# A change to a kernel

A Trainium2 kernel in raw Bass. Each change is traced through the code before it is run; then its result is given, and at the end why.

## The inputs

From the reference program:

~~~python
D_MODEL = 2048
BATCH = 1
SEQ = 256
DEPTH = 2
GRID_W = 64
N_MIXERS = 2
HEAD_DIM = 128
A_HEADS = 16
A_KV_HEADS = 4
ROPE_THETA = 10000.0
A_Q_BLOCK = 128
A_QKV_WIDTH = (A_HEADS + 2 * A_KV_HEADS) * HEAD_DIM
B_GROUPS = ((128, 1), (512, 4), (2048, 16))
B_HEADS_PER_GROUP = 8
B_Q_BLOCK = 64
B_WIDTH = len(B_GROUPS) * B_HEADS_PER_GROUP * HEAD_DIM
B_QKV_WIDTH = 3 * B_WIDTH
REL_BUCKETS = 32
REL_MAX_DISTANCE = 1024
D_FF = 5632
CONV_WIDTH = 3
EPS = 1e-6
NEG_INF = -1e30
N_A_LAYERS = (DEPTH + 1) // 2
N_B_LAYERS = DEPTH // 2
N_MIXERS_2 = 4
GROUP_WIDTH = D_MODEL // N_MIXERS_2
MIX_WIDTH = N_MIXERS_2 * GROUP_WIDTH
N_HEADS = GROUP_WIDTH // HEAD_DIM
Q_BLOCK = 128
RMS_EPS = 1e-6
NEG_INF_2 = -1e30
CMP_LEN = 32
CMP_STRIDE = 16
CMP_HIDDEN = HEAD_DIM
SEL_LEN = 64
SEL_TOPN = 16
WINDOW = 512
FORCED_BONUS = 1e6
MLA_Q_RANK = 384
MLA_KV_RANK = 128
MLA_NOPE = 128
MLA_ROPE = 64
MLA_V = 128
IN_WIDTH = sum(width for _, width in IN_SPLITS)
_drawn_inputs = setup_inputs
def setup_inputs(seed=0):
    out = dict(first_inputs(seed))
    for name, value in second_inputs(seed + 1).items():
        if name != "x":
            out[name + "_2"] = value
    return out
def setup_inputs(seed=0):
    import zlib
    import numpy as np
    out = dict(_drawn_inputs(seed))
    spreads = {}
    factors = {'a_q_gain': 8.0,
     'a_k_gain': 8.0,
     'mix_norm': 6.259,
     'conv_b': 3.063,
     'post_norm_g_2': 2.674,
     'nsa_cmp_pos_k_2': 55.004,
     'nsa_cmp_pos_v_2': 7.559,
     'mla_q_norm_g_2': 8.0,
     'mla_kv_norm_g_2': 8.0}
    for name, (base, spread) in spreads.items():
        noise = np.random.default_rng([zlib.crc32(name.encode()), seed]).standard_normal(out[name].shape)
        drawn = base * np.exp(spread * noise) if base else spread * noise
        out[name] = jnp.asarray(drawn.astype(out[name].dtype))
    for name, factor in factors.items():
        out[name] = (out[name] * factor).astype(out[name].dtype)
    return out
~~~

## The kernel

This version passes the check below. Parts that the changes do not touch are left out, as marked.

~~~python
from contextlib import ExitStack
import concourse.bass as bass
import numpy as np
from concourse import mybir
F32 = mybir.dt.float32
F32R = mybir.dt.float32r
ALU = mybir.AluOpType
ACT = mybir.ActivationFunctionType
AX_X = mybir.AxisListType.X
P = 128
TB = 2
S = TB * P
D = 2048
KT = D // P
FF = 5632
FFC = FF // P
# ... lines 17 to 19 left out
RAW = 4
SPLIT = 2
AHEAD = 2
A_HEADS, A_KV = 16, 4
B_HEADS, B_GROUPS = 8, 3
H2 = 4
N_CMP = (S - 32) // 16 + 1
SKEW = P * (2 * S + 1)
# ... lines 28 to 44 left out
        for part in FFN_PARTS:
# ... lines 46 to 65 left out
    for layer in range(2):
        c0 = 0
        for _, width, cgs in PARTS:
# ... lines 69 to 75 left out
def make_core(nc, w, ctx):
# ... lines 77 to 79 left out
    c.u0 = 0
    c.stages = 0
    c.sems = ExitStack()
    def sb(name, shape, dt=F32):
        return ctx.enter_context(nc.sbuf_tensor(name, shape, dt))
    c.bank = [ctx.enter_context(nc.psum_tensor(f"bank{i}", [P, 512], F32)) for i in range(8)]
    c.raw = [sb(f"raw{i}", [P, UNIT]) for i in range(RAW)]
# ... lines 87 to 89 left out
    c.hh = sb("h_high", [P, KT, S], F32R)
    c.hl = sb("h_low", [P, KT, S], F32R)
    c.yh = sb("y_high", [P, KT, S], F32R)
    c.yl = sb("y_low", [P, KT, S], F32R)
# ... lines 94 to 104 stand in the diff
def load_unit(c, sp, u, i=0, per=0, src=None):
    if src is None:
        if u >= len(c.units):
            return
        src = c.units[u]
    k, n = src.shape[1], src.shape[2]
    if u >= RAW:
        sp.wait_ge(c.w_low, u - RAW + 1 + i * per)
    dst = c.raw[u % RAW][:, 0:k * n].rearrange("p (k n) -> p k n", k=k)
    sp.dma_start(dst, src).then_inc(c.arrived[u % RAW], 16)
def split_high(c, act, u, i=0, per=0):
    if u >= len(c.units):
        return
    act.wait_ge(c.arrived[u % RAW], 16 * (u // RAW + 1) + i * (per // RAW * 16))
# ... lines 119 to 121 left out
    act.activation(c.high[u % SPLIT][:, 0:n], c.raw[u % RAW][:, 0:n], ACT.Copy).then_inc(c.w_high, 1)
# ... lines 123 to 132 left out
def load_steps(c, sp, n):
    for j in range(n):
        load_unit(c, sp, c.u0 + j + RAW)
# ... lines 136 to 139 left out
class Chain:
    def __init__(self, eng, sem):
        self.eng, self.sem, self.n = eng, sem, 0
    def link(self, ins):
        self.n += 1
        ins.then_inc(self.sem, 1)
        self.eng.wait_ge(self.sem, self.n)
def stage(c):
    st = ExitStack()
# ... lines 149 to 152 left out
    def sb(name, shape, dt=F32):
        return st.enter_context(c.nc.sbuf_tensor(tag + name, shape, dt))
    before, c.sems = c.sems, ExitStack()
    sems = []
    def end():
        for s in sems:
            c.nc.gpsimd.sem_clear(s)
        before.close()
    def sem(name):
        sems.append(c.sems.enter_context(c.nc.semaphore(tag + name)))
# ... lines 163 to 168 stand in the diff
        gain_rows = sb("gain_rows", [6 * KT, P])
        conv_rows = sb("conv_rows", [2 * FFC, 2, 4, P])
        small_rows = sb("small_rows", [68, 2, P])
        x_loaded, g_loaded, s_loaded, c_loaded, turned = (sem(n) for n in (
            "x_loaded", "gains_loaded", "small_loaded", "conv_loaded", "turned"))
        block = st.enter_context(c.nc.Block())
        @block.sync
        def _(sp):
            sp.dma_start(c.ident[:, :], consts["ident"]).then_inc(g_loaded, 16)
# ... lines 178 to 181 left out
            for u in range(2):
                load_unit(c, sp, u)
# ... lines 184 to 193 left out
            sp.dma_start(c.causal[:, :, :], consts["causal"]).then_inc(x_loaded, 16)
# ... lines 195 to 198 left out
        def _(act):
            for u in range(AHEAD):
                split_high(c, act, u)
        @block.vector
        def _(dve):
            for u in range(AHEAD):
                split_low(c, dve, u)
            dve.wait_ge(turned, 1)
            dve.tensor_copy(c.gain[:, :], c.bank[0][:, 0:6 * KT])
            for i in range(2):
                dve.wait_ge(turned, 2 + i)
                dve.tensor_copy(c.small[i][:, :], c.bank[1 + i][:, 0:68])
            for i in range(2):
                dve.wait_ge(turned, 4 + i)
                dve.tensor_copy(c.conv[i][:, :, :], c.bank[3 + i][:, 0:8 * FFC].rearrange("p (a k) -> p a k", a=4))
# ... lines 214 to 226 left out
def norm_stage(c, gain_col):
    st, sb, sem = stage(c)
    with st:
# ... lines 230 to 232 left out
        scaled, turned, high, own = sem("scaled"), sem("turned"), sem("high"), sem("own")
        block = st.enter_context(c.nc.Block())
        @block.scalar
        def _(act):
            for t in range(TB):
                act.activation(xn[:, t, :], c.x[:, t, :], ACT.Square, accum_out=stat[:, 0, t:t + 1]).then_inc(squared, 1)
            act.wait_ge(inverted, 1)
            act.activation(stat[:, 3, :], stat[:, 2, :], ACT.Sqrt).then_inc(rooted, 1)
            for b in range(8):
                act.wait_ge(turned, b + 1)
                for k in range(2):
                    ins = act.activation(c.hh[:, 2 * b + k, :], c.bank[b][:, k * S:(k + 1) * S], ACT.Copy,
                                         scale=c.gain[:, gain_col + 2 * b + k:gain_col + 2 * b + k + 1])
                ins.then_inc(high, 1)
# ... lines 247 to 263 left out
        def _(pe):
            for b in range(8):
                pe.wait_ge(scaled, 2)
                for k in range(2):
                    for t in range(TB):
                        kt = 2 * b + k
# ... lines 270 to 276 stand in the diff
    with st:
        taken, row_loaded = sem("taken"), sem("row_loaded")
        block = st.enter_context(c.nc.Block())
        def take_group(dve, g):
            dve.wait_ge(c.w_used, u0 + (g + 1) * per_group)
            if row and g == 0:
                dve.wait_ge(row_loaded, 16)
            for t in range(TB):
                take(dve, g, c.bank[2 * (g % 2) + t], t).then_inc(taken, 1)
        @block.sync
# ... lines 287 to 293 stand in the diff
                split_high(c, act, u0 + j + AHEAD)
        @block.vector
        def _(dve):
            for j in range(n):
                split_low(c, dve, u0 + j + AHEAD)
                if j % per_group == 1 and j > per_group:
                    take_group(dve, j // per_group - 1)
            take_group(dve, n_groups - 1)
        @block.tensor
        def _(pe):
            for g in range(n_groups):
                if g >= 2:
                    pe.wait_ge(taken, 2 * (g - 1))
                for q in range(per_group):
                    u = u0 + g * per_group + q
# ... lines 309 to 319 left out
def add_to_x(c):
    def take(dve, g, bank, t):
# ... lines 322 to 324 left out
def h_chunk(c):
    return lambda k: (c.hh[:, k, :], c.hl[:, k, :])
def y_chunk(c):
    return lambda k: (c.yh[:, k, :], c.yl[:, k, :])
def ffn(c, layer):
    norm_stage(c, GAIN_FFN + layer * KT)
    st, sb, sem = stage(c)
    with st:
        cv = sb("cv", [P, 2, 4, S])
        sg = sb("sg", [P, 2, 2, S])
        centred, conv, silu, gated, rounded, lowered, own, taken = (sem(x) for x in (
            "centred", "conv", "silu", "gated", "rounded", "lowered", "own", "taken"))
        block = st.enter_context(c.nc.Block())
        parts = []
        u = c.u0
        for part in FFN_PARTS:
# ... lines 341 to 347 left out
        def _(sp):
            for u0, s0, slabs, _ in parts:
                for j in range(4):
                    load_unit(c, sp, u0 + j + RAW)
                with sp.Fori(0, slabs // 2 - 1) as i:
                    for j in range(4, 12):
                        load_unit(c, sp, u0 + j + RAW, i, 8, columns(i * 2 + (j // 4 + 1), (j % 4) // 2, (j % 2) * 8, s0))
                for j in range(4 * (slabs - 1), 6 * slabs):
                    load_unit(c, sp, u0 + j + RAW)
        @block.scalar
        def _(act):
# ... lines 359 to 365 left out
            def after(j, u0, s0, n0, i=0):
# ... lines 367 to 369 left out
                elif j == 2:
                    act.wait_ge(conv, s0 + n0 + 3 + i)
# ... lines 372 to 391 left out
        def _(dve):
            def after(j, u0, s0, n0, i=0):
                par = n0 % 2
                if j == 1:
                    dve.wait_ge(centred, 4 * (s0 + n0 + 1) + i * 4)
                    for tap, src, dst in ((0, slice(0, S - 1), slice(1, S)), (2, slice(1, S), slice(0, S - 1))):
                        for q in range(4):
# ... lines 399 to 401 left out
                            if tap:
                                dve.wait_ge(own, 4 * (s0 + n0) + q + 1 + i * 4)
                            ins = dve.scalar_tensor_tensor(out=out, in0=v[:, src], scalar=taps[:, tap, bass.ds(i * 2 + ch, 1)],
                                                           in1=out, op0=ALU.mult, op1=ALU.add)
                            if not tap:
                                ins.then_inc(own, 1)
                    ins.then_inc(conv, 1)
# ... lines 409 to 416 left out
            def take(u0, slabs, g):
# ... lines 418 to 423 left out
            dve.sem_inc(conv, 2)
# ... lines 425 to 446 left out
        def _(pe):
            def slab(u0, s0, n0, i=0):
                par = n0 % 2
                pe.wait_ge(conv, s0 + n0 + 1 + i)
# ... lines 451 to 487 left out
    c.u0 = u
def turn_stage(c, jobs):
    st, sb, sem = stage(c)
    with st:
        turned, taken = sem("turned"), sem("taken")
        block = st.enter_context(c.nc.Block())
        @block.tensor
        def _(pe):
            for j, (pieces, dst, factor) in enumerate(jobs):
                if j >= 8:
                    pe.wait_ge(taken, j - 7)
                at = 0
                for piece in pieces:
                    n, wd = piece.shape[0], piece.shape[1]
                    ins = pe.transpose(c.bank[j % 8][0:wd, at:at + n], piece, c.ident[0:n, 0:n])
                    at += n
                ins.then_inc(turned, 1)
        @block.scalar
        def _(act):
            for j, (pieces, dst, factor) in enumerate(jobs):
                act.wait_ge(turned, j + 1)
                n, wd = sum(p.shape[0] for p in pieces), pieces[0].shape[1]
                if factor is None:
                    act.activation(dst, c.bank[j % 8][0:wd, 0:n], ACT.Silu).then_inc(taken, 1)
                else:
                    act.activation(dst, c.bank[j % 8][0:wd, 0:n], ACT.Copy, scale=factor).then_inc(taken, 1)
def head_pieces(p, t_cols, heads):
    return [p[:, t, t_cols + h * P:t_cols + (h + 1) * P] for h in heads for t in range(TB)]
def attention(c, units, joint=False):
    st, sb, sem = stage(c)
# ... lines 518 to 520 left out
    with st:
# ... lines 522 to 528 left out
        scored, masked, exped, weighted, turned, copied, valued, gated, rounded, lowered, joined, own = (sem(x) for x in (
            "scored", "masked", "exped", "weighted", "turned", "copied", "valued", "gated", "rounded", "lowered", "joined", "own"))
        block = st.enter_context(c.nc.Block())
# ... lines 532 to 538 left out
        def _(pe):
            def scores(n):
                for s, seg in enumerate(units[n]["segs"]):
# ... lines 542 to 544 left out
                    for qb in range(TB):
                        pairs = seg["score"](qb)
# ... lines 547 to 583 left out
        def _(dve):
            chain = Chain(dve, own)
            def maxima(n):
# ... lines 587 to 589 left out
                for s, seg in enumerate(units[n]["segs"]):
                    g = n * ns + s
                    dve.wait_ge(scored, g + 1)
                    for qb in range(TB):
                        src = s_bank(g)[:, qb * S:qb * S + seg["keys"]]
                        dst = prob[:, b, s, qb, 0:seg["keys"]]
# ... lines 596 to 606 left out
            def weights(n):
                b = n % 2
                dve.wait_ge(exped, (n + 1) * ns)
# ... lines 610 to 627 left out
            def output(n):
                for s in range(nout):
# ... lines 630 to 633 left out
                    src = o_bank(n, s)[:, 0:S]
                    if units[n]["gate"] is None:
                        dve.tensor_copy(out[:, s, :], src).then_inc(gated, 1)
                    else:
                        dve.tensor_tensor(out[:, s, :], src, units[n]["gate"], ALU.mult).then_inc(gated, 1)
# ... lines 639 to 654 left out
        def _(act):
            def exps(n):
                b = n % 2
                for s, seg in enumerate(units[n]["segs"]):
# ... lines 659 to 667 left out
                    ins.then_inc(exped, 1)
# ... lines 669 to 688 left out
def mixer_a(c, consts):
    nh = A_HEADS + A_KV
    outer = ExitStack()
    with outer:
        qkv = outer.enter_context(c.nc.sbuf_tensor("a_qkv", [P, TB, nh * P + A_KV * P], F32))
        norm_stage(c, GAIN_MIX)
        def take(dve, g, bank, t):
# ... lines 696 to 698 left out
        st, sb, sem = stage(c)
        with st:
            tab = sb("rope_tab", [P, 2, TB, P])
            gains = sb("rope_gain", [P, 2, P])
            tg = sb("rope_tab_gain", [P, 2, 2, TB, P])
            part = sb("part", [P, nh // 2, P])
            stat = sb("stat", [P, TB, 3, nh])
            loaded, summed, rooted, own = sem("loaded"), sem("summed"), sem("rooted"), sem("own")
            block = st.enter_context(c.nc.Block())
            @block.sync
            def _(sp):
                sp.dma_start(tab[:, :, :, :], consts["a_rope"]).then_inc(loaded, 16)
                for i, name in enumerate(("a_q_gain", "a_k_gain")):
                    g = c.w[name]
                    sp.dma_start(gains[:, i, :], g[0:1, :].broadcast_to([P, P])).then_inc(loaded, 16)
# ... lines 714 to 716 left out
            def _(dve):
                chain = Chain(dve, own)
                dve.wait_ge(loaded, 48)
# ... lines 720 to 750 left out
            def _(act):
                for t in range(TB):
                    act.wait_ge(summed, t + 1)
                    act.activation(stat[:, t, 1, :], stat[:, t, 2, :], ACT.Sqrt).then_inc(rooted, 1)
        turn_stage(c, [(head_pieces(qkv, 0, (h, h + 1)), qk_t[:, h:h + 2, :].rearrange("p h q -> p (h q)"),
                        P ** -0.5 if h < A_HEADS else 1.0) for h in range(0, nh, 2)])
        def unit(h):
            kv = A_HEADS + h // (A_HEADS // A_KV)
# ... lines 759 to 764 left out
def bias_stage(c, consts, scratch):
    st, sb, sem = stage(c)
    with st:
# ... lines 768 to 770 left out
        loaded, filled, product, copied, stored = (sem(x) for x in ("loaded", "filled", "product", "copied", "stored"))
        block = st.enter_context(c.nc.Block())
        @block.sync
        def _(sp):
            sp.dma_start(table[0:32, :], c.w["rel_bias"]).then_inc(loaded, 16)
            sp.dma_start(hot[:, :, :], consts["b_hot"]).then_inc(loaded, 16)
            sp.wait_ge(copied, 3)
            sp.dma_start(scratch[0].rearrange("(g h) n -> h g n", g=B_GROUPS), rows[:, :, :]).then_inc(stored, 16)
            sp.wait_ge(stored, 16)
            skewed = bass.AP(scratch[1].tensor, 0, [[SKEW, B_GROUPS * B_HEADS], [2 * S + 1, P], [1, 2 * S]])
            sp.dma_start(skewed, scratch[0].unsqueeze(1).broadcast_to([B_GROUPS * B_HEADS, P, 2 * S])).then_inc(c.skewed, 16)
        @block.vector
        def _(dve):
            dve.memset(table[32:33, :], 1.0).then_inc(filled, 1)
            for g in range(B_GROUPS):
                dve.wait_ge(product, g + 1)
                dve.tensor_copy(rows[:, g, :], c.bank[g][0:B_HEADS, :]).then_inc(copied, 1)
        @block.tensor
        def _(pe):
            pe.wait_ge(loaded, 32)
            pe.wait_ge(filled, 1)
            for g in range(B_GROUPS):
                pe.matmul(c.bank[g][0:B_HEADS, :], table[:, g * B_HEADS:(g + 1) * B_HEADS], hot[:, g, :],
                          start=True, stop=True).then_inc(product, 1)
def b_project(c, scratch, q_t, k_t, v, bias, first_head):
    st, sb, sem = stage(c)
    u0 = c.u0
    slabs = 3 * B_GROUPS
    with st:
        taken, biased = sem("taken"), sem("biased")
        block = st.enter_context(c.nc.Block())
        @block.sync
        def _(sp):
            sp.wait_ge(c.skewed, 16)
            for i in range(2):
                for g in range(B_GROUPS):
                    row = g * B_HEADS + first_head + i
                    for t in range(TB):
                        src = bass.AP(scratch[1].tensor, row * SKEW + S - 1 - t * P, [[2 * S, P], [1, S]])
                        sp.dma_start(bias[:, i, g, t, :], src).then_inc(biased, 16)
            load_steps(c, sp, 2 * slabs)
            sp.wait_ge(biased, 16 * 2 * B_GROUPS * TB)
        @block.scalar
        def _(act):
            def take(m):
# ... lines 816 to 818 left out
                if kind < 2:
                    dst = (q_t, k_t)[kind][:, g, :, :].rearrange("p h q -> p (h q)")
                    act.activation(dst, bank, ACT.Copy, scale=P ** -0.5 if kind == 0 else 1.0).then_inc(taken, 1)
# ... lines 822 to 828 left out
        def _(dve):
            for j in range(2 * slabs):
                split_low(c, dve, u0 + j + AHEAD)
# ... lines 832 to 851 left out
def mixer_b(c, consts, scratch):
    norm_stage(c, GAIN_MIX + KT)
    outer = ExitStack()
    with outer:
        def sb(name, shape):
            return outer.enter_context(c.nc.sbuf_tensor(name, shape, F32))
# ... lines 858 to 871 left out
def broadcast_row(sp, dst, row, sem):
    sp.dma_start(dst, row.unsqueeze(0).broadcast_to([P, row.shape[0]])).then_inc(sem, 16)
def final_norm_stage(c):
    st, sb, sem = stage(c)
    with st:
# ... lines 877 to 879 left out
        loaded, squared, inverted, rooted, own = (sem(x) for x in ("loaded", "squared", "inverted", "rooted", "own"))
        block = st.enter_context(c.nc.Block())
        @block.sync
        def _(sp):
            broadcast_row(sp, g[:, :], c.w["final_norm"], loaded)
        @block.scalar
        def _(act):
            for t in range(TB):
                act.activation(sq[:, t, :], c.x[:, t, :], ACT.Square, accum_out=stat[:, 0, t:t + 1]).then_inc(squared, 1)
            act.wait_ge(inverted, 1)
            act.activation(stat[:, 3, :], stat[:, 2, :], ACT.Sqrt).then_inc(rooted, 1)
        @block.vector
        def _(dve):
            chain = Chain(dve, own)
            dve.wait_ge(squared, 2)
            chain.link(dve.tensor_scalar(stat[:, 1, :], stat[:, 0, :], 1.0 / D, EPS, ALU.mult, ALU.add))
            dve.reciprocal(stat[:, 2, :], stat[:, 1, :]).then_inc(inverted, 1)
            dve.wait_ge(rooted, 1)
            dve.wait_ge(loaded, 16)
# ... lines 899 to 912 stand in the diff
    return [(head_pieces(p, col, (h, h + 1)), both(dst[:, h:h + 2, :]), factor) for h in range(0, heads, 2)]
def rotate(chain, x3, tab, t, heads, width, part):
    dve, hw = chain.eng, width // 2
    for b in range(2):
        o, q = b * hw, (1 - b) * hw
        chain.link(dve.tensor_tensor(part[:, 0:heads, o:o + hw], x3[:, :, q:q + hw],
                                     tab[:, 1, t, o:o + hw].unsqueeze(1).broadcast_to([P, heads, hw]), ALU.mult))
    chain.link(dve.tensor_tensor(x3, x3, tab[:, 0, t, 0:width].unsqueeze(1).broadcast_to([P, heads, width]), ALU.mult))
    chain.link(dve.tensor_tensor(x3, x3, part[:, 0:heads, 0:width], ALU.add))
def stick_breaking(c, q_t, k_t, value, gate_t, strict, out0):
    st, sb, sem = stage(c)
    with st:
        a = sb("sb_a", [P, H2, TB, S])
        r = sb("sb_r", [P, H2, TB, S])
        w_t = sb("sb_w_t", [P, 2, TB, S])
        out = sb("sb_out", [P, 2, S])
        (scored, sized, exped, logged, summed, powered, weighted, turned, copied, valued, gated, rounded, own) = (
            sem(x) for x in ("scored", "sized", "exped", "logged", "summed", "powered", "weighted", "turned",
                             "copied", "valued", "gated", "rounded", "own"))
        block = st.enter_context(c.nc.Block())
# ... lines 933 to 955 left out
        def _(act):
            for h in range(H2):
                act.wait_ge(scored, h + 1)
                act.activation(both(a[:, h, :, :]), c.bank[h][:, :], ACT.Abs).then_inc(sized, 1)
            for h in range(H2):
                act.wait_ge(sized, h + 1)
                act.activation(a[:, h, :, :], a[:, h, :, :], ACT.Exp, scale=-1.0).then_inc(exped, 1)
            for h in range(H2):
                act.wait_ge(exped, h + 1)
                act.activation(a[:, h, :, :], a[:, h, :, :], ACT.Ln, bias=1.0).then_inc(logged, 1)
            for h in range(H2):
                act.wait_ge(summed, h + 1)
                act.activation(r[:, h, :, :], r[:, h, :, :], ACT.Exp).then_inc(powered, 1)
            for h in range(H2):
                act.wait_ge(turned, h + 1)
                act.activation(both(w_t[:, h % 2, :, :]), c.bank[4 + h % 2][:, :], ACT.Copy).then_inc(copied, 1)
                act.wait_ge(gated, h + 1)
                act.activation(c.yh[:, out0 + h, :], out[:, h % 2, :], ACT.Copy).then_inc(rounded, 1)
# ... lines 974 to 979 stand in the diff
                                                    in1=both(a[:, h, :, :]), op0=ALU.max, op1=ALU.add))
                chain.link(dve.tensor_tensor(a[:, h, :, :], a[:, h, :, :], strict[:, 0, :, :], ALU.mult))
                for qb in range(TB):
                    ins = dve.tensor_tensor_scan(r[:, h, qb, ::-1], strict[:, 1, qb, ::-1], a[:, h, qb, ::-1], 0.0,
# ... lines 984 to 986 left out
            for h in range(H2):
                dve.wait_ge(powered, h + 1)
                dve.tensor_tensor(r[:, h, :, :], r[:, h, :, :], strict[:, 0, :, :], ALU.mult).then_inc(weighted, 1)
            for h in range(H2):
# ... lines 991 to 994 left out
def scoped(c, outer, tag):
    def sb(name, shape, dt=F32):
        return outer.enter_context(c.nc.sbuf_tensor(f"{tag}_{name}", shape, dt))
    return sb
def mixer_sb(c, layer, consts):
    with ExitStack() as outer:
# ... lines 1001 to 1048 stand in the diff
                chain.link(dve.tensor_copy(comp[:, i, :], c.bank[2 + i][0:N_CMP, 0:P]))
            k = comp[:, 0:1, :]
            for b in range(2):
                o, q = b * 64, (1 - b) * 64
                chain.link(dve.tensor_tensor(part[0:N_CMP, :, o:o + 64], k[:, :, q:q + 64],
                                             cmp_tab[:, 1:2, o:o + 64], ALU.mult))
            chain.link(dve.tensor_tensor(k, k, cmp_tab[:, 0:1, :], ALU.mult))
            chain.link(dve.tensor_tensor(k, k, part[0:N_CMP, :, :], ALU.add))
# ... lines 1057 to 1068 stand in the diff
        @block.scalar
        def _(act):
# ... lines 1071 to 1077 stand in the diff
        own = sem("own")
        block = st.enter_context(c.nc.Block())
# ... lines 1080 to 1085 stand in the diff
        @block.scalar
# ... lines 1087 to 1092 stand in the diff
        p = sb("p", [P, TB, 1804])
        q_t, gate_t, ks_t = sb("q_t", [P, H2, S]), sb("gate_t", [P, H2, S]), sb("ks_t", [P, 2, S])
        tok_t = sb("tok_t", [P, 2, S])
        branch = sb("branch", [P, TB, 3 * H2])
# ... lines 1097 to 1116 stand in the diff
            if b == 0:
                return base | dict(keys=N_CMP, mask=cmask[:, 0, :, :], keep=cmask[:, 1, :, :],
                                   score=lambda qb: [(q_t[:, h, qb * P:(qb + 1) * P], kc_t[:, :])],
                                   value=lambda kb: comp[:, 1, :])
            v0 = 896 if b == 1 else 1152
# ... lines 1122 to 1141 stand in the diff
                                     op0=ALU.mult, op1=ALU.min).then_inc(sized, 1)
            dve.wait_ge(logged, 1)
            chain.link(dve.tensor_scalar(f[:, 0, :, :], f[:, 0, :, :], -1.0, 0.0, ALU.mult, ALU.max))
            chain.link(dve.tensor_tensor(f[:, 2, :, :], f[:, 0, :, :], f[:, 1, :, :], ALU.add))
            for t in range(TB):
                dve.tensor_copy(forget[:, t, :, :], f[:, 2, t, :].unsqueeze(2).broadcast_to([P, H2, P]))
        @block.scalar
        def _(act):
            act.wait_ge(sized, 1)
            act.activation(f[:, 1, :, :], f[:, 1, :, :], ACT.Exp).then_inc(exped, 1)
            act.wait_ge(exped, 1)
            act.activation(f[:, 1, :, :], f[:, 1, :, :], ACT.Ln, bias=1.0).then_inc(logged, 1)
def mixer_fox(c, layer, consts):
    with ExitStack() as outer:
# ... lines 1156 to 1167 stand in the diff
            return dict(segs=[dict(
                keys=S, mask=c.causal, keep=None, weight=None,
                score=lambda qb: [(q_t[:, h, qb * P:(qb + 1) * P], k_t[:, h, :])]
                + [(forget[:, t, h, :], upper[:, t, :]) for t in range(TB)],
                value=lambda kb: p[:, kb, 1024 + h * P:1024 + (h + 1) * P])], gate=gate_t[:, h, :], out=[8 + h])
        attention(c, [unit(h) for h in range(H2)])
def latent_norm_stage(c, p):
    st, sb, sem = stage(c)
    with st:
        sq = sb("lat_sq", [P, 384])
        stat = sb("lat_stat", [P, 3, TB, 2])
        inverted, rooted, own = sem("inverted"), sem("rooted"), sem("own")
        block = st.enter_context(c.nc.Block())
        spans = ((0, 384), (384, 512))
        @block.vector
        def _(dve):
            chain = Chain(dve, own)
            for t in range(TB):
                for i, (a, b) in enumerate(spans):
                    x = p[:, t, a:b]
                    chain.link(dve.tensor_tensor_reduce(sq[:, 0:b - a], x, x, 1.0, 0.0, ALU.mult, ALU.add, stat[:, 0, t, i:i + 1]))
            for i, (a, b) in enumerate(spans):
# ... lines 1190 to 1192 left out
            for t in range(TB):
                for i, (a, b) in enumerate(spans):
                    dve.tensor_scalar(p[:, t, a:b], p[:, t, a:b], stat[:, 0, t, i:i + 1], None, ALU.mult)
        @block.scalar
# ... lines 1197 to 1216 stand in the diff
                        ins = pe.matmul(c.bank[4 * t + half][:, 0:384], lat_t[:, k, t * P:(t + 1) * P],
                                        w_uq[:, k, half * 384:(half + 1) * 384], start=k == 0, stop=k == 2)
                    ins.then_inc(product, 1)
                for half in range(2):
                    pe.matmul(c.bank[4 * t + 2 + half][:, :], lat_t[:, 3, t * P:(t + 1) * P],
                              w_ukv[:, half * 512:(half + 1) * 512], start=True, stop=True).then_inc(product, 1)
        @block.vector
        def _(dve):
            for t in range(TB):
                for half in range(2):
                    dve.wait_ge(product, 4 * t + half + 1)
                    dve.tensor_copy(q[:, t, half * 384:(half + 1) * 384], c.bank[4 * t + half][:, 0:384])
                for half in range(2):
                    dve.wait_ge(product, 4 * t + 2 + half + 1)
                    dve.tensor_copy(kv[:, t, half * 512:(half + 1) * 512], c.bank[4 * t + 2 + half][:, :])
def mixer_mla(c, layer, consts, small):
    with ExitStack() as outer:
        sb = scoped(c, outer, f"mla{layer}")
# ... lines 1235 to 1250 stand in the diff
        turn_stage(c, [([q[:, t, h * 192:h * 192 + P] for t in range(TB)], q_t[:, h, :], scale) for h in range(H2)]
                   + [([q[:, t, h * 192 + P:(h + 1) * 192] for t in range(TB)], qr_t[:, h, :], scale) for h in range(H2)]
                   + [([kv[:, t, h * 256:h * 256 + P] for t in range(TB)], k_t[:, h, :], 1.0) for h in range(H2)]
                   + [([p[:, t, 512:576] for t in range(TB)], kr_t[:, :], 1.0)])
        def unit(h):
            return dict(segs=[dict(
# ... lines 1257 to 1259 left out
                value=lambda kb: kv[:, kb, h * 256 + P:(h + 1) * 256])], gate=gate_t[:, h, :], out=[12 + h])
        attention(c, [unit(h) for h in range(H2)])
def post_stage(c, layer, o):
    st, sb, sem = stage(c)
    with st:
# ... lines 1265 to 1267 left out
        loaded, squared, inverted, rooted, own = (sem(x) for x in ("loaded", "squared", "inverted", "rooted", "own"))
        block = st.enter_context(c.nc.Block())
        @block.sync
        def _(sp):
            broadcast_row(sp, g[:, :], c.w["post_norm_g_2"][layer], loaded)
        @block.scalar
        def _(act):
            for t in range(TB):
                if t:
                    act.wait_ge(squared, t)
                act.activation(sq[:, :], o[:, t, :], ACT.Square, accum_out=stat[:, 0, t:t + 1]).then_inc(squared, 1)
            act.wait_ge(inverted, 1)
            act.activation(stat[:, 3, :], stat[:, 2, :], ACT.Sqrt).then_inc(rooted, 1)
        @block.vector
        def _(dve):
# ... lines 1283 to 1287 left out
            dve.wait_ge(loaded, 16)
# ... lines 1289 to 1303 left out
def store_stage(c, out):
    st, sb, sem = stage(c)
    with st:
        stored = sem("stored")
        block = st.enter_context(c.nc.Block())
        @block.sync
        def _(sp):
            sp.dma_start(out[0].rearrange("(t p) d -> p t d", p=P), c.x[:, :, :]).then_inc(stored, 16)
            sp.wait_ge(stored, 16)
def build(nc, w, consts, scratch, out, upto=99):
    with ExitStack() as ctx:
# ... lines 1315 to 1321 left out
        c.sems.close()
# ... lines 1323 to 1352 left out
        "strict": np.ascontiguousarray(np.stack([tiled(k < q), tiled(k < q - 1)], 1)),
        "upper": tiled(q <= k),
# ... lines 1355 to 1358 left out
        "cmask": np.ascontiguousarray(np.stack([tiled(np.where(seen, 0.0, NEG)), tiled(seen)], 1)).astype(f),
        "b_hot": hot,
    }
def kernel(**inputs):
# ... lines 1363 to 1365 left out
    arrays, w, consts = {}, {}, {}
# ... lines 1367 to 1369 left out
    for name, a in constants().items():
        arrays[f"const_{name}"] = a
        consts[name] = nc.dram_tensor(f"const_{name}", a.shape, F32, kind="ExternalInput").ap()
    scratch = [nc.dram_tensor(name, shape, F32, kind="Internal").ap() for name, shape in (
# ... lines 1374 to 1378 left out
~~~

## The check

Each version is built for the chip and then run in the instruction-level simulator with its race detector on. The run must end, and the outputs must be finite and agree with the reference within bounds. A version can fail by a data race, a semaphore race, a deadlock, NaN or inf, wrong values, a read of memory that it has not written, or a refusal by the build. The simulator fills memory that was never written with NaN and refuses most reads of bytes that still belong to an earlier tile.

## Change 1, to the kernel above

~~~diff
--- before.py
+++ after.py
@@ -94,11 +94,14 @@
     c.ident = sb("ident", [P, P])
     c.causal = sb("causal", [P, TB, S])
     c.gain = sb("gain", [P, 6 * KT])
-    c.conv = [sb(f"conv{i}", [P, 4, 2 * FFC]) for i in range(2)]
+    c.conv_all = sb("conv", [P, 2 * 4 * 2 * FFC])
+    c.conv = [c.conv_all[:, i * 8 * FFC:(i + 1) * 8 * FFC].rearrange("p (a k) -> p a k", a=4) for i in range(2)]
     c.small = [sb(f"small{i}", [P, 68]) for i in range(2)]
     c.arrived = [ctx.enter_context(nc.semaphore(f"w_arrived{i}")) for i in range(RAW)]
     c.w_high = ctx.enter_context(nc.semaphore("w_high"))
     c.w_low = ctx.enter_context(nc.semaphore("w_low"))
+    c.preloaded = ctx.enter_context(nc.semaphore("preloaded"))
+    c.n_preloads = 0
     c.skewed = ctx.enter_context(nc.semaphore("bias_skewed"))
     c.w_used = ctx.enter_context(nc.semaphore("w_used"))
     return c
@@ -163,6 +166,14 @@
         return sems[-1]
     st.callback(end)
     return st, sb, sem
+def preload(c, sp, pairs):
+    if pairs and c.n_preloads:
+        sp.wait_ge(c.preloaded, 16 * c.n_preloads)
+    for dst, src in pairs:
+        sp.dma_start(dst, src).then_inc(c.preloaded, 16)
+        c.n_preloads += 1
+def await_preloads(c, eng):
+    eng.wait_ge(c.preloaded, 16 * c.n_preloads)
 def setup_stage(c, consts):
     st, sb, sem = stage(c)
     with st:
@@ -270,7 +281,7 @@
                         ins = pe.transpose(c.bank[b][:, k * S + t * P:k * S + (t + 1) * P],
                                            xn[:, t, kt * P:(kt + 1) * P], c.ident[:, :])
                 ins.then_inc(turned, 1)
-def token_product(c, lhs, n_groups, per_group, take, row=None):
+def token_product(c, lhs, n_groups, per_group, take, row=None, ahead=()):
     st, sb, sem = stage(c)
     u0 = c.u0
     n = n_groups * per_group
@@ -287,7 +298,10 @@
         def _(sp):
             if row:
                 broadcast_row(sp, row[0], row[1], row_loaded)
-            load_steps(c, sp, n)
+            for j in range(n):
+                load_unit(c, sp, u0 + j + RAW)
+                if j == n // 4:
+                    preload(c, sp, ahead)
         @block.scalar
         def _(act):
             for j in range(n):
@@ -899,14 +913,14 @@
             for t in range(TB):
                 dve.scalar_tensor_tensor(out=c.x[:, t, :], in0=c.x[:, t, :], scalar=stat[:, 3, t:t + 1], in1=g[:, :],
                                          op0=ALU.mult, op1=ALU.mult)
-def project_part(c, layer, index, p, brow):
+def project_part(c, layer, index, p, brow, ahead=()):
     name, width, groups = PARTS[index]
     first = sum(q[1] for q in PARTS[:index])
     starts = [sum(groups[:g]) for g in range(len(groups))]
     def take(dve, g, bank, t):
         a, b = starts[g], starts[g] + groups[g]
         return dve.tensor_tensor(p[:, t, a:b], bank[:, 0:groups[g]], brow[:, a:b], ALU.add)
-    token_product(c, h_chunk(c), len(groups), 4, take, row=(brow[:, :], c.w["b_in_2"][layer, first:first + width]))
+    token_product(c, h_chunk(c), len(groups), 4, take, row=(brow[:, :], c.w["b_in_2"][layer, first:first + width]), ahead=ahead)
 def both(ap):
     return ap.rearrange("p h q -> p (h q)")
 def head_jobs(p, col, heads, dst, factor):
@@ -974,6 +988,7 @@
         @block.vector
         def _(dve):
             chain = Chain(dve, own)
+            await_preloads(c, dve)
             for h in range(H2):
                 dve.wait_ge(logged, h + 1)
                 chain.link(dve.scalar_tensor_tensor(out=both(a[:, h, :, :]), in0=c.bank[h][:, :], scalar=0.0,
@@ -1001,48 +1016,33 @@
         sb = scoped(c, outer, f"sb{layer}")
         p = sb("p", [P, TB, 2048])
         q_t, k_t, gate_t = sb("q_t", [P, H2, S]), sb("k_t", [P, H2, S]), sb("gate_t", [P, H2, S])
+        strict = sb("strict", [P, 2, TB, S])
         with ExitStack() as inner:
-            project_part(c, layer, 0, p, scoped(c, inner, f"sb{layer}")("brow", [P, 2048]))
-        strict = sb("strict", [P, 2, TB, S])
-        load_consts(c, [(strict[:, :, :, :], consts["strict"])])
+            project_part(c, layer, 0, p, scoped(c, inner, f"sb{layer}")("brow", [P, 2048]),
+                         ahead=[(strict[:, :, :, :], consts["strict"])])
         turn_stage(c, head_jobs(p, 0, H2, q_t, P ** -0.5) + head_jobs(p, 512, H2, k_t, 1.0)
                    + head_jobs(p, 1536, H2, gate_t, None))
         stick_breaking(c, q_t, k_t, lambda h, kb: p[:, kb, 1024 + h * P:1024 + (h + 1) * P], gate_t, strict, 0)
-def load_consts(c, pairs):
-    st, sb, sem = stage(c)
-    with st:
-        loaded = sem("loaded")
+def compress_stage(c, tok_t, small, comp, cmp_tab, w1k, w1v, w1v_rest, w2):
+    st, sb, sem = stage(c)
+    with st:
+        nb = 32 * N_CMP
+        blk = [c.conv_all[:, 0:nb].rearrange("p (j n) -> p j n", n=N_CMP), sb("cmp_blk", [P, 32, N_CMP])]
+        hid = c.conv_all[:, nb:nb + 2 * N_CMP].rearrange("p (i n) -> p i n", i=2)
+        part = c.conv_all[:, nb + 2 * N_CMP:nb + 2 * N_CMP + P].unsqueeze(1)
+        made, product, activated, rest, own = (sem(x) for x in ("made", "product", "activated", "rest", "own"))
         block = st.enter_context(c.nc.Block())
         @block.sync
         def _(sp):
-            for dst, src in pairs:
-                sp.dma_start(dst, src).then_inc(loaded, 16)
-            sp.wait_ge(loaded, 16 * len(pairs))
-def compress_stage(c, layer, tok_t, small, comp, cmp_tab):
-    st, sb, sem = stage(c)
-    with st:
-        w1 = sb("cmp_w1", [P, 32, P])
-        w2 = sb("cmp_w2", [P, 2, P])
-        blk = sb("cmp_blk", [P, 2, 32, N_CMP])
-        hid = sb("cmp_hid", [P, 2, N_CMP])
-        part = sb("cmp_part", [P, 1, P])
-        loaded, loaded1, made, product, activated, own = (sem(x) for x in ("loaded", "loaded1", "made", "product", "activated", "own"))
-        block = st.enter_context(c.nc.Block())
-        @block.sync
-        def _(sp):
-            for i, name in enumerate(("nsa_cmp_w2_k_2", "nsa_cmp_w2_v_2")):
-                sp.dma_start(w2[:, i, :], c.w[name][layer]).then_inc(loaded, 16)
-            for i, name in enumerate(("nsa_cmp_w1_k_2", "nsa_cmp_w1_v_2")):
-                if i:
-                    sp.wait_ge(product, 1)
-                sp.dma_start(w1[:, :, :], c.w[name][layer].rearrange("(j d) m -> d j m", d=P)).then_inc(loaded1, 16)
+            sp.wait_ge(product, 1)
+            sp.dma_start(w1k[:, 0:16, :], w1v_rest).then_inc(rest, 16)
         @block.vector
         def _(dve):
             chain = Chain(dve, own)
             for i in range(2):
                 base = tok_t[:, i, :]
                 src = bass.AP(base.tensor, base.offset, [list(base.ap[0]), [1, 32], [16, N_CMP]])
-                dve.tensor_tensor(blk[:, i, :, :], src, small[:, i * 32:(i + 1) * 32].unsqueeze(2)
+                dve.tensor_tensor(blk[i][:, :, :], src, small[:, i * 32:(i + 1) * 32].unsqueeze(2)
                                   .broadcast_to([P, 32, N_CMP]), ALU.add).then_inc(made, 1)
             for i in range(2):
                 dve.wait_ge(product, 3 + i)
@@ -1057,12 +1057,14 @@
         @block.tensor
         def _(pe):
             pe.wait_ge(made, 2)
+            await_preloads(c, pe)
             for i in range(2):
-                pe.wait_ge(loaded1, 16 * (i + 1))
                 for j in range(32):
-                    ins = pe.matmul(c.bank[i][:, 0:N_CMP], w1[:, j, :], blk[:, i, j, :], start=j == 0, stop=j == 31)
+                    if i == 1 and j == 16:
+                        pe.wait_ge(rest, 16)
+                    w1 = w1v[:, j, :] if i == 1 and j < 16 else w1k[:, j % 16 if i else j, :]
+                    ins = pe.matmul(c.bank[i][:, 0:N_CMP], w1, blk[i][:, j, :], start=j == 0, stop=j == 31)
                 ins.then_inc(product, 1)
-            pe.wait_ge(loaded, 32)
             for i in range(2):
                 pe.wait_ge(activated, i + 1)
                 pe.matmul(c.bank[2 + i][0:N_CMP, 0:P], hid[:, i, :], w2[:, i, :], start=True, stop=True).then_inc(product, 1)
@@ -1071,7 +1073,7 @@
             for i in range(2):
                 act.wait_ge(product, i + 1)
                 act.activation(hid[:, i, :], c.bank[i][:, 0:N_CMP], ACT.Silu).then_inc(activated, 1)
-def rotate_stage(c, tab, jobs, sigmoid=None):
+def rotate_stage(c, tab, jobs, sigmoid=None, ahead=()):
     st, sb, sem = stage(c)
     with st:
         part = sb("rot_part", [P, 4, P])
@@ -1080,6 +1082,7 @@
         @block.vector
         def _(dve):
             chain = Chain(dve, own)
+            await_preloads(c, dve)
             for t in range(TB):
                 for x3, heads, width in jobs:
                     rotate(chain, x3(t), tab, t, heads, width, part)
@@ -1087,6 +1090,9 @@
         def _(act):
             if sigmoid:
                 act.activation(sigmoid[0], sigmoid[1], ACT.Sigmoid)
+        @block.sync
+        def _(sp):
+            preload(c, sp, ahead)
 def mixer_nsa(c, layer, consts, small):
     with ExitStack() as outer:
         sb = scoped(c, outer, f"nsa{layer}")
@@ -1097,20 +1103,27 @@
         comp, kc_t = sb("comp", [N_CMP, 2, P]), sb("kc_t", [P, N_CMP])
         cmask = sb("cmask", [P, 2, TB, N_CMP])
         cmp_tab = sb("cmp_tab", [N_CMP, 2, P])
+        weights = ExitStack()
+        w1k = scoped(c, weights, f"nsa{layer}")("w1k", [P, 32, P])
+        w2 = scoped(c, weights, f"nsa{layer}")("w2", [P, 2, P])
+        tab = scoped(c, weights, f"nsa{layer}")("tab", [P, 2, TB, P])
+        def w1_rows(name):
+            return c.w[name][layer].rearrange("(j d) m -> d j m", d=P)
         with ExitStack() as inner:
-            project_part(c, layer, 1, p, scoped(c, inner, f"nsa{layer}")("brow", [P, 1804]))
-        with ExitStack() as inner:
-            tab = scoped(c, inner, f"nsa{layer}")("tab", [P, 2, TB, P])
-            load_consts(c, [(tab[:, :, :, :], consts["rope"]), (cmask[:, :, :, :], consts["cmask"]),
-                            (cmp_tab[:, :, :], consts["cmp_rope"])])
-            def heads(col, n):
-                return lambda t: p[:, t, col:col + n * P].rearrange("p (h d) -> p h d", d=P)
-            rotate_stage(c, tab, [(heads(0, 4), 4, P), (heads(768, 1), 1, P), (heads(1024, 1), 1, P)],
-                         sigmoid=(branch[:, :, :], p[:, :, 1280:1292]))
+            project_part(c, layer, 1, p, scoped(c, inner, f"nsa{layer}")("brow", [P, 1804]),
+                         ahead=[(tab[:, :, :, :], consts["rope"]), (cmask[:, :, :, :], consts["cmask"]),
+                                (cmp_tab[:, :, :], consts["cmp_rope"]), (w1k[:, :, :], w1_rows("nsa_cmp_w1_k_2")),
+                                (w2[:, 0, :], c.w["nsa_cmp_w2_k_2"][layer]), (w2[:, 1, :], c.w["nsa_cmp_w2_v_2"][layer])])
+        w1v = scoped(c, weights, f"nsa{layer}")("w1v", [P, 16, P])
+        def heads(col, n):
+            return lambda t: p[:, t, col:col + n * P].rearrange("p (h d) -> p h d", d=P)
+        rotate_stage(c, tab, [(heads(0, 4), 4, P), (heads(768, 1), 1, P), (heads(1024, 1), 1, P)],
+                     sigmoid=(branch[:, :, :], p[:, :, 1280:1292]), ahead=[(w1v[:, :, :], w1_rows("nsa_cmp_w1_v_2")[:, 0:16, :])])
         turn_stage(c, head_jobs(p, 0, H2, q_t, P ** -0.5) + head_jobs(p, 1292, H2, gate_t, None)
                    + head_jobs(p, 512, 2, tok_t, 1.0)
                    + [(head_pieces(p, col, (0,)), ks_t[:, i, :], 1.0) for i, col in enumerate((768, 1024))])
-        compress_stage(c, layer, tok_t, small, comp, cmp_tab)
+        compress_stage(c, tok_t, small, comp, cmp_tab, w1k, w1v, w1_rows("nsa_cmp_w1_v_2")[:, 16:32, :], w2)
+        weights.close()
         turn_stage(c, [([comp[:, 0, :]], kc_t[:, :], 1.0)])
         def seg(h, b):
             base = dict(weight=branch[:, :, h * 3 + b], keep=None, mask=c.causal, keys=S)
@@ -1122,20 +1135,16 @@
             return base | dict(score=lambda qb: [(q_t[:, h, qb * P:(qb + 1) * P], ks_t[:, b - 1, :])],
                                value=lambda kb: p[:, kb, v0:v0 + P])
         attention(c, [dict(segs=[seg(h, b) for b in range(3)], gate=gate_t[:, h, :], out=[4 + h]) for h in range(H2)])
-def forget_stage(c, layer, p, forget):
-    st, sb, sem = stage(c)
-    with st:
-        fb = sb("fox_fb", [P, H2])
+def forget_stage(c, p, fb, forget):
+    st, sb, sem = stage(c)
+    with st:
         f = sb("fox_f", [P, 3, TB, H2])
-        loaded, sized, exped, logged, own = (sem(x) for x in ("loaded", "sized", "exped", "logged", "own"))
-        block = st.enter_context(c.nc.Block())
-        @block.sync
-        def _(sp):
-            broadcast_row(sp, fb[:, :], c.w["fox_forget_bias_2"][layer], loaded)
+        sized, exped, logged, own = (sem(x) for x in ("sized", "exped", "logged", "own"))
+        block = st.enter_context(c.nc.Block())
         @block.vector
         def _(dve):
             chain = Chain(dve, own)
-            dve.wait_ge(loaded, 16)
+            await_preloads(c, dve)
             for t in range(TB):
                 chain.link(dve.tensor_tensor(f[:, 0, t, :], p[:, t, 1536:1540], fb[:, :], ALU.add))
             dve.scalar_tensor_tensor(out=f[:, 1, :, :], in0=f[:, 0, :, :], scalar=-1.0, in1=f[:, 0, :, :],
@@ -1156,12 +1165,14 @@
         sb = scoped(c, outer, f"fox{layer}")
         p = sb("p", [P, TB, 2052])
         q_t, k_t, gate_t = sb("q_t", [P, H2, S]), sb("k_t", [P, H2, S]), sb("gate_t", [P, H2, S])
+        upper = sb("upper", [P, TB, S])
+        fb = sb("fb", [P, H2])
         with ExitStack() as inner:
-            project_part(c, layer, 2, p, scoped(c, inner, f"fox{layer}")("brow", [P, 2052]))
-        upper = sb("upper", [P, TB, S])
+            project_part(c, layer, 2, p, scoped(c, inner, f"fox{layer}")("brow", [P, 2052]),
+                         ahead=[(upper[:, :, :], consts["upper"]),
+                                (fb[:, :], c.w["fox_forget_bias_2"][layer].unsqueeze(0).broadcast_to([P, H2]))])
         forget = sb("forget", [P, TB, H2, P])
-        load_consts(c, [(upper[:, :, :], consts["upper"])])
-        forget_stage(c, layer, p, forget)
+        forget_stage(c, p, fb, forget)
         turn_stage(c, head_jobs(p, 0, H2, q_t, P ** -0.5) + head_jobs(p, 512, H2, k_t, 1.0)
                    + head_jobs(p, 1540, H2, gate_t, None))
         def unit(h):
@@ -1197,20 +1208,14 @@
         def _(act):
             act.wait_ge(inverted, 1)
             act.activation(stat[:, 0, :, :], stat[:, 2, :, :], ACT.Sqrt).then_inc(rooted, 1)
-def expand_stage(c, layer, lat_t, q, kv):
-    st, sb, sem = stage(c)
-    with st:
-        w_uq = sb("w_uq", [P, 3, 768])
-        w_ukv = sb("w_ukv", [P, 1024])
-        loaded, product = sem("loaded"), sem("product")
-        block = st.enter_context(c.nc.Block())
-        @block.sync
-        def _(sp):
-            sp.dma_start(w_uq[:, :, :], c.w["mla_w_uq_2"][layer].rearrange("(k p) n -> p k n", p=P)).then_inc(loaded, 16)
-            sp.dma_start(w_ukv[:, :], c.w["mla_w_ukv_2"][layer]).then_inc(loaded, 16)
+def expand_stage(c, lat_t, q, kv, w_uq, w_ukv):
+    st, sb, sem = stage(c)
+    with st:
+        product = sem("product")
+        block = st.enter_context(c.nc.Block())
         @block.tensor
         def _(pe):
-            pe.wait_ge(loaded, 32)
+            await_preloads(c, pe)
             for t in range(TB):
                 for half in range(2):
                     for k in range(3):
@@ -1235,16 +1240,22 @@
         p = sb("p", [P, TB, 1088])
         gate_t, lat_t = sb("gate_t", [P, H2, S]), sb("lat_t", [P, 4, S])
         q, kv = sb("q", [P, TB, 768]), sb("kv", [P, TB, 1024])
+        tab = sb("tab", [P, 2, TB, 64])
+        weights = ExitStack()
+        w_uq = scoped(c, weights, f"mla{layer}")("w_uq", [P, 3, 768])
+        w_ukv = scoped(c, weights, f"mla{layer}")("w_ukv", [P, 1024])
         with ExitStack() as inner:
-            project_part(c, layer, 3, p, scoped(c, inner, f"mla{layer}")("brow", [P, 1088]))
+            project_part(c, layer, 3, p, scoped(c, inner, f"mla{layer}")("brow", [P, 1088]),
+                         ahead=[(tab[:, :, :, :], consts["rope64"]),
+                                (w_uq[:, :, :], c.w["mla_w_uq_2"][layer].rearrange("(k p) n -> p k n", p=P)),
+                                (w_ukv[:, :], c.w["mla_w_ukv_2"][layer])])
         latent_norm_stage(c, p)
         turn_stage(c, head_jobs(p, 576, H2, gate_t, None)
                    + [(head_pieces(p, k * P, (0,)), lat_t[:, k, :], small[:, 64 + k:65 + k]) for k in range(4)])
-        expand_stage(c, layer, lat_t, q, kv)
+        expand_stage(c, lat_t, q, kv, w_uq, w_ukv)
+        weights.close()
         q_t, k_t = sb("q_t", [P, H2, S]), sb("k_t", [P, H2, S])
         qr_t, kr_t = sb("qr_t", [64, H2, S]), sb("kr_t", [64, S])
-        tab = sb("tab", [P, 2, TB, 64])
-        load_consts(c, [(tab[:, :, :, :], consts["rope64"])])
         rotate_stage(c, tab, [(lambda t: q[:, t, :].rearrange("p (h d) -> p h d", d=192)[:, :, P:192], H2, 64),
                               (lambda t: p[:, t, 512:576].unsqueeze(1), 1, 64)])
         scale = 192 ** -0.5
~~~

### Trace

1. Hunks in order.
- make_core: `conv_all` [P, 704] replaces two [P, 4, 88] tensors. `c.conv[i]` becomes a view. New semaphore `preloaded` and count `n_preloads`.
- New helpers `preload` and `await_preloads`.
- token_product and project_part: `ahead`, issued on SP at `j == n // 4`.
- stick_breaking: a DVE wait before `strict` is read.
- mixer_sb: `strict` is allocated before the projection. `load_consts` goes.
- compress_stage: scratch in `conv_all`, weights in `w1k`, `w1v`, `w2`, semaphore `rest`.
- rotate_stage: a DVE wait and an SP preload. mixer_nsa: a `weights` stack.
- forget_stage and mixer_fox: `fb` and `upper` are preloaded.
- expand_stage and mixer_mla: `w_uq`, `w_ukv` and `tab` are preloaded.

2. Are the `conv_all` views right? `8 * FFC` = 8*44 = 352 and 4*88 = 352, so view 0 is columns 0..351 and view 1 is 352..703. The setup copy into `c.conv[i][:, :, :]` has `a=4`, the same shape. The total of 704 floats is 2816 bytes, as before. Indexing is now on an access pattern instead of a tensor. The line that makes `taps` is left out, but three-dimensional indexing of a view, `bass.ds` included, meets the same steps [88, 1].

3. Does the compress scratch fit? `N_CMP` = (256-32)//16+1 = 15 and `nb` = 480. `hid` takes 480..509 and `part` takes 510..637, below 704. The three ranges are disjoint. `part` has shape [P, 1, 128] and is used as `part[0:N_CMP, :, o:o + 64]`, as before. PE, DVE and ACT may all use fp32 SBUF operands, and 4-byte elements start on 4-byte multiples.

4. Does the scratch destroy taps that an FFN still needs? Both layers' `c.conv` are overwritten in the first mixer_nsa. The calls in `build` are left out. The unit list puts `for part in FFN_PARTS` earlier, and only afterwards comes `for layer in range(2)` over `PARTS`. Units are consumed in sequence through `c.u0`, so every FFN unit precedes every unit of sb, nsa, fox and mla. Taps are read only in ffn, hence the bytes are dead by then. The second model has `post_stage` and no convolution stage in the printed text.

5. Do the `preloaded` counts agree? Per layer: sb 1, nsa 6 then 1, fox 2, mla 3, in all 13.
- Layer 0, sb: no wait, one DMA, count 1. stick_breaking waits for 16.
- nsa: SP waits 16, issues six, count 7. rotate_stage's DVE body comes first in the code and waits 112. SP there waits 112 and then issues `w1v`, count 8. compress_stage's PE waits 128.
- fox: SP waits 128, issues two, count 10. forget_stage waits 160.
- mla: SP waits 160, issues three, count 13. expand_stage and rotate_stage wait 208.
- Layer 1 begins with a wait of 208 and ends at 416.

Could part of a later DMA fill an earlier wait? The Trainium skill warns that two DMAs sharing a semaphore can satisfy an intermediate count early. Each wait here is for a whole batch, and the next batch is issued only after SP saw the full previous total. The `w1v` increments can begin only once the value is 112, so they cannot help DVE reach 112.

If the block bodies ran with SP first, DVE would wait 128, which is merely later.

6. Can SP deadlock at the preload? For project_part 0, n = 16 and the preload comes after j = 4. Its wait concerns DMAs already issued, which depend on no compute. Units j = 0..4 are issued before it and j = 5..15 after, each behind its unchanged `w_low` wait. `load_steps` was the same `load_unit(c, sp, c.u0 + j + RAW)` loop as printed. An empty `ahead` issues nothing, so mla's rotate_stage has an idle SP body.

7. Who orders each preloaded buffer for its reader?
- `strict`: the printed reads are on DVE, after the new wait.
- `tab` (nsa), `cmask`, `cmp_tab`: DVE waited 112 in rotate_stage. Their printed readers, `rotate`, the compress rotation and the attention masking, come after it in the same or later blocks.
- `w1k`, `w2`, `w1v`: PE waits 128 before its first matmul.
- `upper`: PE reads it in attention with no wait of its own. forget_stage's DVE waits 160 first, and the completion of that block lies between, as with every cross-stage handoff such as `forget` itself.
- `fb`: DVE, after 160. `w_uq`, `w_ukv`: PE, after 208. `tab` (mla): DVE, after 208.

8. Compress, by hand. i = 0: j = 0..31 read `w1k[:, j, :]` and `blk[0]`. The last matmul increments `product` to 1. SP, waiting for 1, then overwrites `w1k[:, 0:16, :]`. Could that write meet a pending read? The increment is on the engine instruction, and matmuls complete in program order, so all 32 reads are over.

i = 1: j = 0..15 read `w1v`, rows 0..15 of the v weights. At j = 16 PE waits `rest` 16, and j = 16..31 read `w1k[:, 0..15]`, rows 16..31 of v. The wait inside an accumulation group changes nothing: bank 1 keeps start at j = 0 and stop at j = 31. `product` then reaches 2, and the second matmuls give 3 and 4, matching DVE's `3 + i`. `w2` and `hid` keep their indices. `rest` has one producer and its full count is awaited before the block ends.

9. Are buffers freed or reused under a live DMA? `brow` is read only by `take`, inside token_product. `w1v` may take its bytes, but it is allocated after `inner` closes and written in rotate_stage's block, after that stage. The `w1v` DMA may run through turn_stage, where the buffer is still owned by `weights`. PE awaits it before `weights.close()`. In mla, `w_uq` and `w_ukv` are awaited and used in expand_stage before closing. The stacks close last-in first-out: `inner` before `w1v` exists, and each stage before `weights`.

10. Space in nsa. Persistent outside `weights`: `p` 14432, `q_t`, `gate_t`, `ks_t`, `tok_t` 8192, `branch` 96, `comp` 1024, `kc_t` 60, `cmask` 240, `cmp_tab` 1024, in all 25068. `w1k` 16384, `w2` 1024 and `tab` 2048 bring 44524.
- With `brow` 7216: 51740.
- With `w1v` 8192 and `rot_part` 2048: 54764.
- In compress, with `w1v` and `cmp_blk` 1920: 54636.

The fixed base includes the unprinted `UNIT`, so the limit is compared with a passing stage. mixer_a's rope stage holds `qkv` 24576, `rope_tab` 2048, gains 1024, `rope_tab_gain` 4096, `part` 5120 and `stat` 480, plus `qk_t` of 20*256*4 = 20480. `qk_t` is used right after that stage, and its allocation must be in the three lines left out before it. That is 57824, about 3 KiB above the new peak. mla's projection takes near 49.9 KB with `brow`, fox and sb lower.

11. Removed `load_consts`: every printed call is replaced. Lines of mixer_b are left out, so a call there cannot be excluded, but nothing printed shows one. The `fb` source broadcast is the same row as `broadcast_row` gave.

12. Weighing: no certain fault was found. The riskiest access is the overwrite of `w1k[:, 0:16, :]` while compression runs, closed by `sp.wait_ge(product, 1)` before it and `pe.wait_ge(rest, 16)` after it. The reuse of `conv_all` rests on the unit order, and the nsa space on the comparison with mixer_a. The forecast is that the version passes.

Verdict before the run: it passes the check (chance of passing: 86 in 100).

### Result

The version passed the check.

## Why change 1 passed

A near version failed with a semaphore race:

~~~text
SemaphoreRace: DVE (I-21977) waits for semaphore $106 preloaded >= 112, which can be met by SP (I-21429) (incremented it to 64), SP (I-21430) (incremented it to 80), SP (I-21431) (incremented it to 96), SP (I-21432) (incremented it to 112) and also by SP (I-21430) (incremented it to 80), SP (I-21431) (incremented it to 96), SP (I-21432) (incremented it to 112), SP (I-22030) (incremented it to 128): on hardware the wait may pass after either.
~~~

From that version to this one:

~~~diff
--- before.py
+++ after.py
@@ -168,4 +168,6 @@
     return st, sb, sem
 def preload(c, sp, pairs):
+    if pairs and c.n_preloads:
+        sp.wait_ge(c.preloaded, 16 * c.n_preloads)
     for dst, src in pairs:
         sp.dma_start(dst, src).then_inc(c.preloaded, 16)
~~~

The riskiest point is one semaphore, `preloaded`, shared by thirteen DMAs per layer. In layer 0 the sb part raises it to 16 and the six nsa DMAs raise it to 112. `rotate_stage` then runs `await_preloads(c, dve)`, a wait for 112, while the SP body of the same block issues the `w1v` DMA, whose full count is 128.

The line that keeps this right is in `preload`: `sp.wait_ge(c.preloaded, 16 * c.n_preloads)`, guarded by `if pairs and c.n_preloads:`. At that call it is a wait for 112, so the `w1v` DMA starts only after all seven earlier ones have landed and cannot help meet the DVE wait.

The near version lacks exactly those two lines. Its message says the DVE wait for 112 can be met by SP increments up to I-21432 (112), or by a set without I-21429 that includes SP I-22030, which raised the count to 128. I-22030 is likely the `w1v` DMA. By the message, the DVE wait could then be met without the increment of one earlier load.

The deciding rule is in the message and in the Trainium skill's page on DMA: when DMAs in flight share a semaphore, a later one's engine completions can fill an earlier count. The `w1k` overwrite is closed separately by `sp.wait_ge(product, 1)` and `pe.wait_ge(rest, 16)`.

On a chip. No chip run of this version is shown, and a pass in the simulator leaves that open.

The trace in hindsight. The forecast was right. Step 5 decided it: the increments "can begin only once the value is 112", which is what the near version lost.

Step 10 is false. "8192" for `q_t`, `gate_t`, `ks_t`, `tok_t` is 12288, since `H2` is 4. So "25068" is 29164, "44524" is 48620, "51740" is 55836, "54764" is 58860 and "54636" is 58732. `mixer_a` at 57824 is then 1036 bytes below the nsa peak, not "about 3 KiB above". Also "fox and sb lower" fails for sb: `stick_breaking` reaches 55296, above mla's 49920 with `brow`.

Space, the unit order of step 4 and mixer_b in step 11 rested on left-out lines, as did n = 16 in step 6 and where `qk_t` is allocated; the pass settles that the build fits.

To carry over. When DMA batches in several stages share one counting semaphore, check that each batch is ordered after every wait on the earlier total, or that the issuing engine waits for that full total before it starts the batch, including where the next batch is issued in the same block as a reader's wait for the previous one.
